# A change to a kernel

A Trainium2 kernel in raw Bass. Each change is traced through the code before it is run; then its result is given, and at the end why.

## The inputs

From the reference program:

~~~python
D_MODEL = 1024
BATCH = 1
SEQ = 256
DEPTH = 1
DEC_BATCH = 1
DEC_SEQ = 64
PAST_LEN = 256
CHUNK = 64
QBLOCK = 128
RMS_EPS = 1e-6
SSM_GROUPS = 32
SSM_GROUP_CH = 16
SSM_WIDTH = SSM_GROUPS * SSM_GROUP_CH
SSM_STATE = 64
DT_MIN = 0.001
DT_MAX = 0.1
MLA_HEADS = 8
QK_NOPE = 64
QK_ROPE = 32
QK_HEAD = QK_NOPE + QK_ROPE
V_HEAD = 64
Q_LORA = 384
KV_LORA = 256
ROPE_BASE = 10000.0
MLA_WIDTH = MLA_HEADS * V_HEAD
MEM_TOKENS = 256
MEM_HEADS = 4
MEM_HEAD = 128
MEM_WIDTH = MEM_HEADS * MEM_HEAD
N_BRANCHES = 3
IN_WIDTH = SSM_WIDTH + Q_LORA + KV_LORA + QK_ROPE + MEM_WIDTH + N_BRANCHES * D_MODEL
N_EXPERT_GROUPS = 4
EXPERTS_PER_GROUP = 8
N_EXPERTS = N_EXPERT_GROUPS * EXPERTS_PER_GROUP
TOP_K_IN_GROUP = 2
EXPERT_FF = 256
kernel_name = "hybrid_s5_mla_memxattn_hiermoe_stream_step"
~~~

The reference program's inputs, by name, type and shape:

~~~text
x_prompt: float32 [1, 256, 1024]
x_sample: float32 [1, 64, 1024]
cache_mla_ckv: float32 [1, 1, 256, 256]
cache_mla_kpe: float32 [1, 1, 256, 32]
cache_ssm_re: float32 [1, 1, 32, 64]
cache_ssm_im: float32 [1, 1, 32, 64]
cache_mem_k: float32 [1, 1, 256, 4, 128]
cache_mem_v: float32 [1, 1, 256, 4, 128]
mem_prompt: float32 [1, 256, 1024]
g_attn: float32 [1, 1024]
w_in: float32 [1, 1024, 4768]
ssm_a_re: float32 [1, 32, 64]
ssm_a_im: float32 [1, 32, 64]
ssm_log_dt: float32 [1, 32]
ssm_b_re: float32 [1, 32, 64, 16]
ssm_b_im: float32 [1, 32, 64, 16]
ssm_c_re: float32 [1, 32, 16, 64]
ssm_c_im: float32 [1, 32, 16, 64]
ssm_d: float32 [1, 512]
w_glu: float32 [1, 512, 2048]
g_qlat: float32 [1, 384]
w_uq: float32 [1, 384, 768]
g_kvlat: float32 [1, 256]
w_ukv: float32 [1, 256, 1024]
g_qn: float32 [1, 96]
g_kn: float32 [1, 96]
w_o_mla: float32 [1, 512, 1024]
g_mem: float32 [1, 1024]
w_mem_kv: float32 [1, 1024, 1024]
g_mqn: float32 [1, 128]
g_mkn: float32 [1, 128]
w_o_mem: float32 [1, 512, 1024]
w_out: float32 [1, 1024, 1024]
g_ffn: float32 [1, 1024]
w_rg: float32 [1, 1024, 4]
b_rg: float32 [1, 4]
w_re: float32 [1, 1024, 32]
b_re: float32 [1, 4, 8]
w_e1: float32 [1, 32, 1024, 256]
w_e3: float32 [1, 32, 1024, 256]
w_e2: float32 [1, 32, 256, 1024]
~~~

## The kernel

This version passes the check below. Parts that the changes do not touch are left out, as marked.

~~~python
import math
from contextlib import ExitStack
import numpy as np
import concourse.bass as bass
from concourse import mybir
F32 = mybir.dt.float32
I32 = mybir.dt.int32
ALU = mybir.AluOpType
ACT = mybir.ActivationFunctionType
AX = mybir.AxisListType
D = 1024
KD = D // 128
SEQ, DEC, PAST, MEMT = 256, 64, 256, 256
TOK = SEQ + DEC
TILES = [(0, 128), (128, 128), (256, 64)]
NT = len(TILES)
# ... lines 17 to 19 left out
H, NOPE, ROPE, QK, VH = 8, 64, 32, 96, 64
QL, KVL = 384, 256
MH, MD = 4, 128
EPS = 1e-6
SCALE_MLA = 1.0 / math.sqrt(QK)
SCALE_MEM = 1.0 / math.sqrt(MD)
NEG = -1e30
NG, EPG = 4, 8
NE, FF = NG * EPG, 256
B = 32
PAIRS, TEAM = NE // 2, 128 // B
TEAMS = NE // TEAM
NJ = (TOK - 1) // B
NOV = (2 * TOK - NE) // B
# ... lines 34 to 40 stand in the diff
C_U, C_QL, C_KV, C_QM, C_GATE = 0, 512, 896, 1184, 1696
DGROUPS = [(0, 3), (3, 3), (6, 2)]
OGROUPS = [(0, 6), (6, 2)]
# ... lines 44 to 79 left out
CHUNKS = [("u0", KD, 256), ("u1", KD, 256), ("qm0", KD, 256), ("qm1", KD, 256), ("mk0", KD, 256),
# ... lines 81 to 96 left out
CHUNK_NO = {c[0]: n for n, c in enumerate(CHUNKS)}
# ... lines 98 to 102 left out
KQ_UNITS = [("k", j, half) for j in range(5) for half in (0, 1)] + [("q", t, half) for t in range(NT) for half in (0, 1)]
NORM_LAG, KQ_LAG, KQ_BUFS = 1, 4, 5
RING = 5
STATES = 5
def across(unit):
    _, t, _, nh = unit
# ... lines 109 to 119 left out
def attention_order(units):
    last = len(units) - 1
# ... lines 122 to 159 left out
        for _ in range(n):
# ... lines 161 to 236 left out
    return out
TAIL = [("wout", 0, 0), ("wout", 1, 0), ("wout", 2, 0), ("wout", 0, 1), ("yT", 0), ("wout", 1, 1), ("route", 0),
        ("wout", 2, 1), ("wout", 2, 2), ("yT", 1), ("wout", 1, 2), ("route", 1), ("wout", 0, 2), ("yT", 2), ("route", 2)]
# ... lines 240 to 252 stand in the diff
def emptier(unit):
    if unit[0] in ("mem", "mla"):
        return "act"
    return "dve" if unit[0].startswith("out") else "act"
def units_in_order():
    out = [(("xT", t, g), ("dve", "act")[g]) for t in range(NT) for g in range(2)]
    out += [(("u", 0), "act"), ("par", "act")] + [(("u", m), "act") for m in range(1, 4)]
# ... lines 260 to 266 left out
UNITS = units_in_order()
UNIT_NO = {k: n for n, (k, _) in enumerate(UNITS)}
# ... lines 269 to 281 left out
NORMS = ([("x", t) for t in range(NT)] + [("m", t) for t in range(2)] + [("qm", t) for t in range(NT)]
# ... lines 283 to 286 left out
NORM_HEADS = {"x": 1, "m": 1, "ql": 1, "ck": 1, "qm": MH, "mk": MH, "kq": 4, "f": 1}
def norm_rows(key):
# ... lines 289 to 291 left out
    if kind == "kq":
        what, j, _ = KQ_UNITS[n]
        return KEYS[j][1] if what == "k" else TILES[j][1]
    return TILES[n][1]
class Steps:
    def __init__(self, eng, own):
        self.eng, self.own, self.count = eng, own, {}
    def mark(self, ins, sem=None, by=1):
# ... lines 300 to 303 left out
    def after(self, *marks):
        for sem, n in marks:
            self.eng.wait_ge(sem, n)
def build(nc, a, o, scratch):
    ctx = ExitStack()
    with ctx:
# ... lines 310 to 313 left out
        def place(at, *tensors):
            out = []
            for name, shape, *dt in tensors:
                out.append(nc.alloc_sbuf_tensor_at(name, shape, dt[0] if dt else F32, offset=at))
                at += size(shape, *dt)
            return out, at
        at0 = 16512
        (X0,), at1 = place(at0, ("X0", [128, NT, D]))
        (qT,), _ = place(at0, ("qT", [128, H, TOK]))
        (X,), _ = place(at0, ("X", [128, NT, D]))
        (cst, halves), at2 = place(at1, ("cst", [128, NCONST]), ("halves", [128, 4]))
        (sums, rstd, means), at3 = place(at2, ("sums", [128, len(NORMS), 4]), ("rstd", [128, len(NORMS), 4]), ("means", [128, len(NORMS), 4]))
        (hid, hidT, WG, tmp, rid_ov), _ = place(at2, ("hid", [128, 2, 128]), ("hidT", [128, 2, 128]), ("WG", [128, TOK]), ("tmp", [128, NT, 128]),
                                          ("rid_ov", [128, 2, NT]))
# ... lines 328 to 331 left out
        (bbar, btmp), _ = place(at4, ("bbar", [128, 2, GP, CH]), ("btmp", [128, 4, GP, CH]))
        (KQ, ropet), _ = place(at4, ("KQ", [128, KQ_BUFS, 4, QK]), ("ropet", [128, 2, 2, 4, ROPE]))
# ... lines 334 to 336 left out
        (h2,), _ = place(at4, ("h2", [128, NT, D]))
        (qlat, ckv), at6 = place(at5, ("qlat", [128, NT, QL]), ("ckv", [128, 5, KVL + ROPE]))
        (gateA,), _ = place(at5, ("gateA", [128, KD, TOK]))
        (Ek, ncmp, jcmp, cnt, tp), _ = place(
            at5, ("Ek", [128, 3, NT, NE]), ("ncmp", [128, NE, NJ]), ("jcmp", [128, 2, NT, NJ]), ("cnt", [128, 4, NE]),
            ("tp", [128, 2, NT, NE]))
        (yT,), _ = place(at5 + size([128, 2, D // 2]), ("yT", [128, KD, 128]))
        (yb, xg, S, Sg, xT), at_routes = place(at5, ("yb", [128, 2, D // 2]), ("xg", [128, D]), ("S", [128, NT, 128]), ("Sg", [128, NT, 128]),
                                               ("xT", [128, KD, 128]))
# ... lines 346 to 361 left out
        (mkT, qmT), _ = place(at8 + 22528, ("mkT", [128, 2, MH, MEMT]), ("qmT", [128, MH, TOK]))
        (ckT, qlT, V, kT), _ = place(at8, ("ckT", [128, 2, 576]), ("qlT", [128, 3, TOK]), ("V", [128, 5, 512]), ("kT", [128, H, 576]))
        (braw, bpad, craw, cpad), at10 = place(at9, ("braw", [128, 2, GP, CH]), ("bpad", [128, 2, GP, 2, CH]), ("craw", [128, 2, 4, ST]),
                                            ("cpad", [128, 2, 4, 2, ST]))
        (P, PT), _ = place(at9, ("P", [128, 3, 512]), ("PT", [128, 2, 512]))
# ... lines 367 to 371 left out
        (finrow,), _ = place(at11, ("finrow", [GP, 4, 128]))
        (hT, oTmem, oTmla), at13 = place(at12, ("hT", [128, KD, TOK]), ("oTmem", [128, 4, TOK]), ("oTmla", [128, 4, TOK]))
        (gsmall,), _ = place(at12 + size(hT.shape) + size(oTmem.shape), ("gsmall", [128, QL + KVL + 2 * QK + 2 * MD]))
# ... lines 375 to 379 left out
        (crossed1,), _ = place(late + size(uT.shape) + size(gelu.shape), ("crossed1", [128, 2, TOK]))
# ... lines 381 to 383 left out
        (s5raw, dtraw), _ = place(late + 10240, ("s5raw", [GP, 5, 128]), ("dtraw", [GP, 2]))
        E13, E2 = [None] * UPS, [None] * DOWNS
        at = at8
        for kind, n in (("up", 0), ("up", 1), ("down", 0), ("down", 1), ("up", 2), ("up", 3), ("down", 2), ("down", 3), ("down", 4)):
            if kind == "up":
# ... lines 389 to 398 stand in the diff
        ident = const("ident")
        rope = const("rope").rearrange("p (n c d) -> p n c d", n=3, c=2)
        g_ql = gsmall[:, 0:QL]
# ... lines 402 to 405 left out
        names = """x0_loaded x1_loaded x2_loaded x_again gx_loaded params_loaded ident_loaded const_loaded early_loaded warm_ready gains_loaded mem_loaded s5_loaded cache_loaded
            gffn_loaded router_loaded psum_full emptied_act emptied_dve sums_ready rstd_ready h_ready mem_ready
            s5_raw_ready s5_scaled s5_mag_ready s5_reduced s5_sin_ready s5_den s5_rden s5_padded s5_angles s5_trig turn_tables
# ... lines 409 to 417 stand in the diff
        down_loaded = [sem(f"down_loaded{i}") for i in range(DOWNS)]
        def bank(key):
            return PS[:, UNIT_NO[key] % RING, :]
        def emptied_at(n):
            who = UNITS[n][1]
            return s["emptied_" + who], sum(1 for _, w in UNITS[:n + 1] if w == who)
        def chunk(name, kt, cols):
            return W[SLOT_OF[CHUNK_NO[name]]][:, 0:kt * cols].rearrange("p (k n) -> p k n", k=kt)
        def chunk_view(name):
            _, kt, cols = CHUNKS[CHUNK_NO[name]]
# ... lines 428 to 466 left out
        def _(sp):
            st = Steps(sp, None)
            stored = []
            def store(dst, src):
                stored.append(st.mark(sp.dma_start(dst, src), s["stored"], 16))
            def load_chunk(n):
                if FORMER[n] is not None:
                    sp.wait_ge(s["psum_full"], UNIT_NO[LAST_USE[CHUNKS[FORMER[n]][0]]] + 1)
# ... lines 475 to 520 left out
            for t in range(2):
                sp.wait_ge(s["mk_ready"], t + 1)
                sp.wait_ge(*emptied_at(UNIT_NO["mv1", t]))
# ... lines 524 to 534 left out
            sp.wait_ge(s["psum_full"], UNIT_NO["mla", "S", len(MLA_UNITS) - 1] + 1)
            for t, (f, n) in enumerate(TILES):
                sp.dma_start(X[0:n, t, :], xp[f:f + n, :] if t < 2 else xs).then_inc(s["x_again"], 16)
# ... lines 538 to 542 left out
            def load_up(e):
                for k0, k1 in ((0, KD),) if e < NE - 1 else ((0, LAST_K), (LAST_K, KD)):
                    for n in range(2):
                        sp.dma_start(E13[e % UPS][:, n, k0:k1, :], e13_src[n][:, e, k0:k1, :])                            .then_inc(up_loaded[e % UPS] if k0 == 0 else s["last_up_loaded"], 16)
            def load_down(e):
                for j0, j1 in ((0, 2),) if e < NE - 1 else ((0, 1), (1, 2)):
                    sp.dma_start(E2[e % DOWNS][:, j0:j1, :], e2_src[:, e, j0:j1, :])                        .then_inc(down_loaded[e % DOWNS] if j0 == 0 else s["last_down_loaded"], 16)
            def done(key):
                sp.wait_ge(s["psum_full"], UNIT_NO[key] + 1)
# ... lines 552 to 570 left out
            load_down(2)
            load_chunk(CHUNK_NO["wout1"])
            load_chunk(CHUNK_NO["wout2"])
            load_down(3)
            load_down(4)
            sp.wait_ge(s["merged"], KD)
            load_down(5)
# ... lines 578 to 583 stand in the diff
                    sp.dma_start(E13[e][:, n], e13_src[n][:, e + UPS]).then_inc(up_loaded[e], 16)
            for p in range(PAIRS):
                ups, downs = (range(2 * p + n, min(2 * p + 2 + n, NE)) for n in (UPS, DOWNS))
                if p > 0 and ups:
                    sp.wait_ge(s["ab_full"], p + 1)
                    for e in ups:
                        if e != NE - 2:
                            load_up(e)
# ... lines 592 to 600 stand in the diff
                sp.wait_ge(s["y_mm"], PAIRS)
                with sp.Fori(0, OV_TEAMS) as i:
                    sp.wait_ge(s["ov_done"], i + 1)
                    for b in range(TEAM):
                        e = sp.value_load(ovi[0:1, bass.ds(TEAM * i + b, 1)], min_val=0, max_val=NE - 1)
                        for n in range(2):
                            sp.dma_start(E13[b][:, n, :, :], e13_src[n][:, bass.ds(e, 1), :, :].rearrange("p e k n -> p (e k) n"))\
                                .then_inc(s["ov_w"], 16)
                        sp.dma_start(E2[b][:], e2_src[:, bass.ds(e, 1), :, :].rearrange("p e k n -> p (e k) n")).then_inc(s["ov_w"], 16)
# ... lines 610 to 617 stand in the diff
        @block.tensor
        def _(pe):
            mm = nc.tensor.matmul
            def begin(key):
                n = UNIT_NO[key]
                if n >= RING:
                    pe.wait_ge(*emptied_at(n - RING))
# ... lines 625 to 631 left out
            def emptied(key):
                pe.wait_ge(*emptied_at(UNIT_NO[key]))
# ... lines 634 to 719 left out
            def s5_turn(q):
# ... lines 721 to 727 left out
                mm(PS[:, BU + 1, 0:TOK], wB[x:x + 32, 1, t, :], crossed(t)[x:x + 32], start=True, stop=True).then_inc(s["bu_full"], 1)
# ... lines 729 to 746 left out
            def attention(kind, units, step, m):
# ... lines 748 to 752 left out
                    _, t, h0, heads = units[m]
# ... lines 754 to 777 left out
                    else:
                        emptied((kind, "PT", m))
                        across_ = 1 if mem_ else 2
                        for i in range(heads // across_):
                            for b, rows_ in enumerate(kb):
                                for r in range(across_):
# ... lines 784 to 786 left out
                                    if mem_:
                                        values = mv[0:rows_, t // 2, b, MD * h:MD * h + MD]
                                    else:
                                        values = V[0:rows_, (0 if t < 2 else 2) + b, VH * h:VH * h + VH]
# ... lines 791 to 872 left out
            def route(t):
# ... lines 874 to 882 left out
            def first_ranks():
                pe.wait_ge(s["onehot_ready"], 1)
                pe.wait_ge(s["const_loaded"], 16)
                mm(PS[:, YB, 0:NE], const("upper"), both[:, 0, :], start=True, stop=True).then_inc(s["rank_full"], 1)
            def next_ranks():
                pe.wait_ge(s["onehot_ready"], 2)
                mm(PS[:, YB, NE:2 * NE], const("upper"), both[:, 1, :], start=True, stop=False)
                mm(PS[:, YB, NE:2 * NE], const("ones"), both[:, 0, :], start=False, stop=True).then_inc(s["rank_full"], 1)
                for t in range(NT - 1):
                    mm(PS[:, LAST_RANKS, 0:2 * NE], const("ones"), both[:, t:t + 1, :].broadcast_to([128, 2, NE]), start=(t == 0), stop=False)
            def last_ranks():
                pe.wait_ge(s["onehot_ready"], NT)
                mm(PS[:, LAST_RANKS, 0:NE], const("upper", DEC), both[0:DEC, 2, :], start=False, stop=False)
# ... lines 896 to 901 stand in the diff
            def rows_done(banks, full):
                for c in range(2):
                    for t in range(NT):
                        ins = tile_rows(banks, t, c)
                    ins.then_inc(full, 1)
# ... lines 907 to 919 stand in the diff
                    f, n = TILES[t]
                    token_major((kind, g, t), use(f"wout{g}"), 0, 128 * DGROUPS[g][1], mergedT, f, n, KD,
                                s["merged"] if (kind, g, t) == TAIL[0] else None)
                elif kind == "yT":
                    if which[0] == NT - 1:
                        choose_first(0, 0)
                    rows_turned(*which)
                    if which[0] == 1:
                        first_ranks()
                    if which[0] == NT - 1:
                        next_ranks()
# ... lines 931 to 977 stand in the diff
                    pe.wait_ge(up_loaded[e], 32)
                for m, (full, x_half) in enumerate(((s["first_gates"], True), (s["ab_full"], False))):
# ... lines 980 to 992 stand in the diff
                par = p % 2
# ... lines 994 to 1000 stand in the diff
                pe.wait_ge(s["ht_ready"], p + 1)
                if p > 0:
                    pe.wait_ge(s["y_dve"], p)
                    pe.wait_ge(s["y_act"], p)
                second = (s["last_down_loaded"], 16) if p == PAIRS - 1 else None
                down_products([(2 * p + n) % DOWNS for n in range(2)], p % 2, second).then_inc(s["y_mm"], 1)
            def down_products(slots, par, second=None):
                for j in range(2):
                    if j == 1 and second is not None:
                        pe.wait_ge(*second)
# ... lines 1011 to 1045 stand in the diff
                    up(p)
                if p > 0 and p % 2 == 0:
                    add_team(p // 2 - 1, range(3))
                elif p % 2 == 1 and p < PAIRS - 1:
                    choose(p // 2 + 1)
                hid_transpose(p)
# ... lines 1052 to 1080 stand in the diff
                        down_products([2 * h, 2 * h + 1], h).then_inc(s["ov_y_mm"], 1)
# ... lines 1082 to 1090 stand in the diff
            fn = nc.scalar.activation
            junk_at = [None] * 4
            def full(key):
                act.wait_ge(s["psum_full"], UNIT_NO[key] + 1)
                return bank(key)
            def empty(dst, src, func=ACT.Copy, **kw):
                return st.mark(fn(dst, src, func, **kw), s["emptied_act"])
# ... lines 1098 to 1126 left out
            def s5_functions():
                act.wait_ge(s["s5_scaled"], 1)
                fn(s5tmp[:, 2, :], s5tmp[:, 0, :], ACT.Exp).then_inc(s["s5_mag_ready"], 1)
                act.wait_ge(s["s5_reduced"], 1)
                fn(s5tmp[:, 5, :], s5tmp[:, 4, :], ACT.Sin).then_inc(s["s5_sin_ready"], 1)
                fn(s5tmp[:, 6, :], s5tmp[:, 4, :], ACT.Sin, scale=0.5).then_inc(s["s5_sin_ready"], 1)
# ... lines 1133 to 1180 left out
            def attention(kind, units, step, m):
# ... lines 1182 to 1190 left out
                _, nh = across(units[m])
# ... lines 1192 to 1199 left out
                if step == "S":
# ... lines 1201 to 1203 left out
                    scale = 1.0 if kind == "mla" and t < 2 else SCALE_MEM if kind == "mem" else SCALE_MLA
# ... lines 1205 to 1216 left out
            def query_latents(t):
                f, n = TILES[t]
                if t == 0:
                    act.wait_ge(s["stored"], 16 * 10)
# ... lines 1221 to 1256 left out
            def y_squared(t):
# ... lines 1258 to 1260 left out
                fn(gelu[:, t % 2, :], uT[:, t, :], ACT.Square).then_inc(s["y_square"], 1)
            def y_tanh(t):
                act.wait_ge(s["y_inner"], t + 1)
                fn(gelu[:, t % 2, :], gelu[:, t % 2, :], ACT.Tanh, scale=math.sqrt(2 / math.pi)).then_inc(s["y_tanh"], 1)
            run = {"mkT": memory_keys, "qmT": memory_queries, "qlT": query_latents, "ckT": key_latents, "kq": latents_up,
                   "kqT": heads_transposed, "s5T": s5_operand, "finals": last_states, "z0": y_squared, "z2": y_tanh}
            for kind, *which in MIDDLE:
# ... lines 1268 to 1271 left out
                elif kind.startswith("gate"):
                    if (kind, which[0]) == ("gateA", 0):
                        act.wait_ge(s["stored"], 16 * 10)
# ... lines 1275 to 1278 left out
            for d in range(KD):
                src = full(("glug", d))
                if d >= 2:
                    act.wait_ge(*emptied_at(UNIT_NO["gluv", d - 2]))
                empty(gsig[:, d % 2, :], src[:, 0:TOK], ACT.Tanh, scale=0.5)
            for t, (f, n) in enumerate(TILES):
                act.wait_ge(*emptied_at(UNIT_NO[LAST_WOUT[t]]))
                sumsq(("f", t), [X[0:n, t, :]])
                for g in range(2):
                    empty(yT[:, 4 * g:4 * g + 4, 0:n], full(("yT", t, g))[:, 0:4 * n].rearrange("p (k n) -> p k n", k=4))
            act.wait_ge(s["logits_in"], 1)
# ... lines 1290 to 1350 stand in the diff
            V_ = nc.vector
            def full(key):
                dve.wait_ge(s["psum_full"], UNIT_NO[key] + 1)
                return bank(key)
            def link(ins, sem_=None):
                st.after(st.mark(ins, sem_))
            def norm(key):
                dve.wait_ge(s["rstd_ready"], NORM_NO[key] + 1)
                return rstd[0:norm_rows(key), NORM_NO[key], 0:NORM_HEADS[key[0]]]
            def scaled_rows(dst, src, r, gain, ready):
                V_.scalar_tensor_tensor(dst, src, r, gain, ALU.mult, ALU.mult).then_inc(ready, 1)
# ... lines 1362 to 1374 left out
            def x_copy(t):
                f, n = TILES[t]
                src = full(("xT", t, 0))[:, 0:4 * n].rearrange("p (k n) -> p k n", k=4)
                st.mark(V_.tensor_tensor(hT[:, 0:4, f:f + n], src, gx[:, 0:4, None].broadcast_to([128, 4, n]), ALU.mult), s["emptied_dve"])
# ... lines 1379 to 1468 left out
            def attention(kind, units, step, m):
                unit0 = 0 if kind == "mem" else len(MEM_UNITS)
                w = soft[:, (unit0 + m) % 4]
                _, nh = across(units[m])
                if step == "R":
                    dve.wait_ge(*emptied_at(UNIT_NO[kind, "S", m]))
                    V_.reciprocal(w[:, 2, 0:nh], w[:, 1, 0:nh]).then_inc(s["sums_inverted"], 1)
                if step == "S":
# ... lines 1477 to 1480 left out
                    if kind == "mla" and t < 2:
                        mask = const(f"mask{t}")[0:n, None, :].broadcast_to([n, nh, nk])
                        link(V_.scalar_tensor_tensor(heads, heads, SCALE_MLA, mask, ALU.mult, ALU.add))
                        V_.tensor_reduce(w[:, 0, 0:nh], heads, AX.X, ALU.max, negate=True).then_inc(s["scores_max"], 1)
# ... lines 1485 to 1560 left out
            for d in range(KD):
# ... lines 1562 to 1565 left out
                if d == 0:
                    dve.wait_ge(*emptied_at(UNIT_NO["gateA", KD - 1]))
# ... lines 1568 to 1717 left out
            def overflow_teams():
# ... lines 1719 to 1722 left out
                V_.tensor_copy(ovi[:, 0:OV_TEAMS * TEAM], ovf[:, 1, :]).then_inc(s["ov_ready"], 1)
                filled, first = ovcmp[:, 0, 0:OV_TEAMS], ovcmp[:, 1, 0:1]
                link(V_.tensor_scalar(first, incl[0:1, NE - 1:NE], 128.0 / TEAM, None, ALU.mult))
                link(V_.tensor_tensor(filled, const("teams")[0:1, 0:OV_TEAMS], first.broadcast_to([1, OV_TEAMS]), ALU.is_lt))
                link(V_.tensor_reduce(first, filled, AX.X, ALU.add))
                V_.tensor_copy(ovi[:, OV_TEAMS * TEAM:], first).then_inc(s["ov_ready"], 1)
                st.mark(V_.tensor_scalar(rid_ov[:], rid, float(NE * B), None, ALU.subtract))
                dve.sem_inc(s["ov_done"], 1)
            def hidden(p):
# ... lines 1732 to 1738 stand in the diff
            def hid_copy(p):
                par = p % 2
# ... lines 1741 to 1752 stand in the diff
                dve.wait_ge(s["gated"], g)
# ... lines 1754 to 1789 stand in the diff
                    for t in range(NT):
                        first_places(t, x).then_inc(s["ov_step"], 1)
                    dve.wait_ge(s["ov_step"], OV_STEPS * i + 3)
                    for t in range(NT):
                        all_places(t, x).then_inc(s["ov_chosen"], 1)
                    for k in range(2):
                        for t in range(NT):
                            gated_places(k, t, x).then_inc(s["ov_step"], 1)
                    dve.wait_ge(s["ov_step"], OV_STEPS * i + 9)
                    all_gated().then_inc(s["ov_gated"], 1)
                    V_.tensor_scalar(rid_ov[:], rid_ov[:], 128.0, None, ALU.subtract).then_inc(s["ov_step"], 1)
                    for h in range(2):
# ... lines 1802 to 1819 stand in the diff
            g_ = nc.gpsimd
            def link(ins, sem_=None):
                st.after(st.mark(ins, sem_))
            def norms(first, last):
                for n in range(first, last):
                    key = NORMS[n]
                    rows_, heads = norm_rows(key), NORM_HEADS[key[0]]
# ... lines 1827 to 1834 left out
            pool.wait_ge(*emptied_at(UNIT_NO["par"]))
# ... lines 1836 to 1873 left out
            pool.wait_ge(s["psum_full"], UNIT_NO["xT", NT - 1, 1] + 1)
# ... lines 1875 to 1886 left out
            def turn_tables(q):
# ... lines 1888 to 1900 left out
                g_.tensor_copy(T[:, :, SEQ:TOK], T[:, :, 0:DEC]).then_inc(s["turn_tables"], 1)
# ... lines 1902 to 1935 left out
~~~

## The check

Each version is built for the chip and then run in the instruction-level simulator with its race detector on. The run must end, and the outputs must be finite and agree with the reference within bounds. A version can fail by a data race, a semaphore race, a deadlock, NaN or inf, wrong values, a read of memory that it has not written, or a refusal by the build. The simulator fills memory that was never written with NaN and refuses most reads of bytes that still belong to an earlier tile.

## Change 1, to the kernel above

~~~diff
--- before.py
+++ after.py
@@ -34,7 +34,7 @@
 NBLK = NE + NOV
 OV_TEAMS = -(-NOV // TEAM)
 FAR = 65536.0
-UPS, DOWNS = 7, 6
+UPS, DOWNS = 7, 7
 KEYS = [(0, 128), (128, 128), (256, 128), (384, 128), (512, 64)]
 KEY_OF_TILE = [0, 1, 4]
 POS_OF_KEY = [0, 1, 0, 1, 2]
@@ -240,13 +240,7 @@
 LAST_WOUT = [("wout", 2, 0), ("wout", 2, 1), ("wout", 0, 2)]
 SUMS = [(2, (0, 1)), (0, (0,)), (0, (1,)), (1, (0,)), (1, (1,))]
 LAST_K = 6
-ADDS = sum(len(cs) for _, cs in SUMS)
 OV_STEPS = 3 + 6 + 1 + 2
-def added_by(n):
-    return ADDS * (n // len(SUMS)) + sum(len(cs) for _, cs in SUMS[:n % len(SUMS) + 1])
-LAST_SUMS = len(SUMS) * (TEAMS - 1)
-def sum_bank(m):
-    return (6, 7, 0, 1, 2)[m - LAST_SUMS] if m >= LAST_SUMS else 6 + m % len(SUMS) % 2
 MIDDLE = middle()
 NOT_UNITS = ("turn_in", "turn_scan", "turn_back", "norm_qm", "norm_mk", "norm_kq", "norm_ql", "norm_ck",
              "z0", "z1", "z2", "z3", "last_y", "finals", "mem_shares", "mla_shares")
@@ -389,10 +383,15 @@
                 (E13[n],), at = place(at, (f"E13_{n}", [128, 2, KD, FF]))
             else:
                 (E2[n],), at = place(at, (f"E2_{n}", [128, 2, D]))
+        (E2[6],), _ = place(at0, ("E2_6", [128, 2, D]))
         (E2[5], E13[4], E13[5], E13[6]), at15 = place(late, ("E2_5", [128, 2, D]), *[(f"E13_{n}", [128, 2, KD, FF]) for n in (4, 5, 6)])
         PS = ctx.enter_context(nc.psum_tensor("PS", [128, 8, 512], F32))
-        BU, YB, FIRST_ROWS = 5, 7, 5
+        BU, YB = 5, 7
         LAST_RANKS = len(UNITS) % RING
+        AB, ROWS, Y = LAST_RANKS, 5, 6
+        HT = slice(256, 384)
+        SUM = dict(zip(SUMS, [UNIT_NO[key] % RING for key in (LAST_WOUT[NT - 1], ("yT", 2, 0), ("yT", 2, 1), ("route", 2))] + [YB]))
+        assert len({AB, ROWS, Y, *SUM.values()}) == 8
         def const(name, rows_=128):
             x, y = CONST[name] if name in CONST else EARLY[name]
             return (cst if name in CONST else early)[0:rows_, x:y]
@@ -409,9 +408,9 @@
             bu_full bu_free h_state y_full y_skipped y_square y_inner y_tanh z_ready finals_copied finals_full
             finals_out ql_ready ck_ready qm_ready mk_ready scores_max sums_inverted shares_ready kq_ready gcol_ready gcol_loaded merged h2_ready
             router_ready logits_in logits_exp onehot_ready rank_full chosen ov_ready gated rows_full rows_ready weights_full weights_ready xt_full xt_ready
-            ab_full tanh_ready hid_ready ht_full ht_ready y_mm y_dve y_act sum_full sum_added
+            ab_full tanh_ready hid_ready ht_full ht_ready y_mm y_dve y_act sum_full seeded rows_out_dve rows_out_act
             ov_w ov_chosen ov_gated ov_rows_full ov_rows_ready ov_weights_full ov_weights_ready ov_xt_full ov_xt_ready ov_ab ov_tanh ov_hid ov_ht_full ov_ht_ready ov_y_mm ov_y_dve ov_sum_full
-            ov_added ov_step ov_done stored pe_passed act_step dve_step pool_step dve_moe ov_half last_up_loaded last_down_loaded first_gates""".split()
+            ov_step ov_done stored pe_passed act_step dve_step pool_step dve_moe ov_half last_up_loaded last_down_loaded first_gates""".split()
         s = {n: sem(n) for n in names}
         chunk_loaded = [sem(f"chunk_loaded{i}") for i in range(WSLOTS)]
         up_loaded = [sem(f"up_loaded{i}") for i in range(UPS)]
@@ -578,6 +577,9 @@
             done(LAST_WOUT[NT - 1])
             for e in range(4, UPS):
                 load_up(e)
+            sp.wait_ge(s["seeded"], 1)
+            sp.wait_ge(s["h2_ready"], NT + 1)
+            load_down(DOWNS - 1)
             for n, (sem_, value) in enumerate(((s["first_gates"], 1), (s["ab_full"], 1))):
                 sp.wait_ge(sem_, value)
                 for e in range(2):
@@ -592,9 +594,13 @@
                 if downs:
                     sp.wait_ge(s["y_mm"], p + 1)
                 for e in downs:
-                    load_down(e)
+                    if e < NE - 2:
+                        load_down(e)
                 if NE - 2 in ups:
                     load_up(NE - 2)
+                if NE - 1 in downs:
+                    load_down(NE - 2)
+                    load_down(NE - 1)
             sp.wait_ge(s["ov_ready"], 2)
             teams = sp.value_load(ovi[0:1, OV_TEAMS * TEAM:], min_val=0, max_val=OV_TEAMS)
             with sp.If(teams > 0):
@@ -610,8 +616,9 @@
                 sp.wait_ge(s["ov_done"], OV_TEAMS + 1)
             for n, (t, cs) in enumerate(SUMS):
                 f, rows_ = TILES[t]
-                sp.wait_ge(s["sum_added"], added_by(len(SUMS) * (TEAMS - 1) + n))
                 dst = o["y_p"][f:f + rows_, :] if t < 2 else o["y_s"]
+                for c in cs:
+                    sp.wait_ge(s["rows_out_act" if c else "rows_out_dve"], (n + 1) // 2 + 1)
                 c0, c1 = 512 * cs[0], 512 * cs[-1] + 512
                 store(dst[:, c0:c1], X[0:rows_, t, c0:c1])
             st.after(stored[-1])
@@ -896,6 +903,14 @@
                 mm(PS[:, LAST_RANKS, NE:2 * NE], const("ones", DEC), both[0:DEC, 2, :], start=False, stop=True).then_inc(s["rank_full"], 1)
             def warming(out, cols):
                 mm(PS[:, out, 0:cols], ident, h2[:, 0, 0:cols], start=True, stop=True)
+            def seed(n):
+                t, cs = SUMS[n]
+                rows_ = TILES[t][1]
+                for c in cs:
+                    r = 64 * c if len(cs) > 1 else 0
+                    ins = mm(PS[r:r + rows_, SUM[SUMS[n]], :], ident[0:rows_, 0:rows_], X[0:rows_, t, 512 * c:512 * c + 512],
+                             start=True, stop=False)
+                return ins
             def tile_rows(banks, t, c):
                 n = TILES[t][1]
                 return mm(PS[:, banks + c, :], S[0:n, t, :], h2[0:n, t, 512 * c:512 * c + 512], start=(t == 0), stop=(t == NT - 1))
@@ -907,13 +922,15 @@
             def choose_first(t, c):
                 pe.wait_ge(s["chosen"], t + 1)
                 pe.wait_ge(s["h2_ready"], t + 1 + (c if t == NT - 1 else 0))
-                ins = tile_rows(FIRST_ROWS, t, c)
+                ins = tile_rows(ROWS, t, c)
                 if t == NT - 1:
                     ins.then_inc(s["rows_full"], 1)
             def choose(g):
                 pe.wait_ge(s["chosen"], g + NT)
-                pe.wait_ge(s["xt_ready"], 2 * g)
-                rows_done(0, s["rows_full"])
+                pe.wait_ge(s["weights_ready"], g)
+                pe.wait_ge(s["y_dve"], 2 * g - 1)
+                pe.wait_ge(s["y_act"], 2 * g - 1)
+                rows_done(ROWS, s["rows_full"])
             for kind, *which in TAIL:
                 if kind == "wout":
                     g, t = which
@@ -931,47 +948,47 @@
                         choose_first(0, 1)
                 else:
                     route(*which)
-            spare = UNIT_NO[LAST_WOUT[NT - 1]] % RING
             for c in range(2):
                 choose_first(1, c)
-            warming(spare, 512)
+            emptied(LAST_WOUT[NT - 1])
+            seed(0)
             last_ranks()
-            warming(spare, 512)
-            warming(spare, 256)
+            seed(1)
+            seed(2)
             for c in range(2):
                 choose_first(2, c)
-            warming(spare, 256)
+            emptied(("route", NT - 1))
+            seed(3)
+            seed(4).then_inc(s["seeded"], 1)
             pe.wait_ge(s["emptied_dve"], sum(1 for _, w in UNITS if w == "dve"))
             pe.wait_ge(s["emptied_act"], sum(1 for _, w in UNITS if w == "act"))
-            def row_transposes(full):
-                for k in range(KD):
-                    ins = nc.tensor.transpose(PS[:, k // 4, 128 * (k % 4):128 * (k % 4) + 128], xg[:, k::KD], ident)
-                    if k % 4 == 3:
-                        ins.then_inc(full, 1)
-            def x_transposes(g):
-                pe.wait_ge(s["rows_ready"], 2 * g + 2)
-                row_transposes(s["xt_full"])
+            def row_transposes(h, bank_, full):
+                for k in range(4):
+                    ins = nc.tensor.transpose(PS[:, bank_, 128 * k:128 * k + 128], xg[:, 4 * h + k::KD], ident)
+                ins.then_inc(full, 1)
+            def x_transposes(g, h):
+                if h == 0:
+                    pe.wait_ge(s["rows_ready"], 2 * g + 2)
+                elif g > 0:
+                    pe.wait_ge(s["xt_ready"], 2 * g + 1)
+                row_transposes(h, ROWS if g > 0 else ROWS + h, s["xt_full"])
             def weight_transposes(full):
                 for t, (f, n) in enumerate(TILES):
-                    ins = nc.tensor.transpose(PS[:, 7, f:f + n], Sg[0:n, t, :], ident[0:n, 0:n])
+                    ins = nc.tensor.transpose(PS[:, ROWS, f:f + n], Sg[0:n, t, :], ident[0:n, 0:n])
                 ins.then_inc(full, 1)
             def spread(g):
                 pe.wait_ge(s["gated"], g + 1)
-                if g > 0:
-                    pe.wait_ge(s["sum_added"], added_by(len(SUMS) * (g - 1) + 3))
                 weight_transposes(s["weights_full"])
             def up(p):
                 for e in (2 * p, 2 * p + 1):
                     pe.wait_ge(up_loaded[e % UPS], 32 * (e // UPS + 1))
                 pe.wait_ge(s["xt_ready"], 2 * (p // 2) + 1)
-                if p >= 2:
-                    pe.wait_ge(s["hid_ready"], p - 1)
                 for k in range(KD):
                     if k == 4:
                         pe.wait_ge(s["xt_ready"], 2 * (p // 2) + 2)
                     if (p, k) == (PAIRS - 1, LAST_K):
                         pe.wait_ge(s["last_up_loaded"], 32)
-                    ins = up_products(k, [(2 * p + n) % UPS for n in range(2)], 64 * (p % 2), p % 2)
+                    ins = up_products(k, [(2 * p + n) % UPS for n in range(2)], 64 * (p % 2))
                 ins.then_inc(s["ab_full"], 1)
             def first_up():
                 for e in range(2):
@@ -980,13 +997,13 @@
                     for k in range(KD):
                         if x_half and k % 4 == 0:
                             pe.wait_ge(s["xt_ready"], k // 4 + 1)
-                        ins = up_products(k, range(2), 0, 0, slice(m, m + 1))
+                        ins = up_products(k, range(2), 0, slice(m, m + 1))
                     ins.then_inc(full, 1)
-            def up_products(k, slots, place_, par, which=slice(0, 2)):
+            def up_products(k, slots, place_, which=slice(0, 2)):
                 for n, slot in enumerate(slots):
                     for j in range(2):
                         r = 64 * n + B * j
-                        ins = mm(PS[r:r + B, 2 + par, 128 * which.start:128 * which.stop], xT[:, k, place_ + B * n:place_ + B * n + B],
+                        ins = mm(PS[r:r + B, AB, 128 * which.start:128 * which.stop], xT[:, k, place_ + B * n:place_ + B * n + B],
                                  E13[slot][:, which, k, j::2], start=(k == 0), stop=(k == KD - 1))
                 return ins
             def hid_transpose(p):
@@ -994,7 +1011,7 @@
                 pe.wait_ge(s["hid_ready"], p + 1)
                 if p > 0:
                     pe.wait_ge(s["ht_ready"], p)
-                nc.tensor.transpose(PS[:, 4, 0:128], hid[:, par, :], ident).then_inc(s["ht_full"], 1)
+                nc.tensor.transpose(PS[:, AB, HT], hid[:, par, :], ident).then_inc(s["ht_full"], 1)
             def down(p):
                 for e in (2 * p, 2 * p + 1):
                     pe.wait_ge(down_loaded[e % DOWNS], 16 * (e // DOWNS + 1))
@@ -1011,35 +1028,32 @@
                     for c in range(2):
                         for n, slot in enumerate(slots):
                             r = 64 * c + B * n
-                            ins = mm(PS[r:r + B, 5, :], hidT[:, par, 64 * n + B * j:64 * n + B * j + B],
+                            ins = mm(PS[r:r + B, Y, :], hidT[:, par, 64 * n + B * j:64 * n + B * j + B],
                                      E2[slot][:, j, 512 * c:512 * c + 512], start=(j == 0), stop=(j == 1))
                 return ins
-            def sum_products(n):
-                t, cs = SUMS[n % len(SUMS)]
+            def sum_products(n, last=False):
+                t, cs = SUMS[n]
                 f, rows_ = TILES[t]
                 for c in cs:
                     r = 64 * c if len(cs) > 1 else 0
-                    ins = mm(PS[r:r + rows_, sum_bank(n), :], WG[:, f:f + rows_], yb[:, c, :], start=True, stop=True)
+                    ins = mm(PS[r:r + rows_, SUM[SUMS[n]], :], WG[:, f:f + rows_], yb[:, c, :], start=False, stop=last)
                 return ins
             def add_team(g, ns):
                 for n in ns:
-                    m = len(SUMS) * g + n
                     if n == 0:
                         pe.wait_ge(s["weights_ready"], g + 1)
                         pe.wait_ge(s["y_dve"], 2 * g + 2)
                         pe.wait_ge(s["y_act"], 2 * g + 2)
-                        if g > 0:
-                            pe.wait_ge(s["sum_added"], ADDS * g)
-                    if n >= 2 and m < LAST_SUMS:
-                        pe.wait_ge(s["sum_added"], added_by(m - 2))
-                    sum_products(m).then_inc(s["sum_full"], 1)
-            x_transposes(0)
+                    sum_products(n, g == TEAMS - 1).then_inc(s["sum_full"], 1)
+            x_transposes(0, 0)
+            x_transposes(0, 1)
             for p in range(PAIRS):
                 if p == PAIRS - 1:
                     pe.wait_ge(s["ov_ready"], 2)
                     teams = pe.value_load(ovi[0:1, OV_TEAMS * TEAM:], min_val=0, max_val=OV_TEAMS)
+                    pe.wait_ge(s["weights_ready"], TEAMS)
                     for _ in range(2):
-                        warming(0, 512)
+                        warming(ROWS, 512)
                 if p == 0:
                     first_up()
                 else:
@@ -1052,29 +1066,31 @@
                 if p > 0 and p % 2 == 0:
                     add_team(p // 2 - 1, range(3, len(SUMS)))
                 elif p % 2 == 1 and p < PAIRS - 1:
-                    x_transposes(p // 2 + 1)
+                    x_transposes(p // 2 + 1, 0)
                 if p % 2 == 0:
                     spread(p // 2)
                 down(p)
+                if p % 2 == 1 and p < PAIRS - 1:
+                    x_transposes(p // 2 + 1, 1)
             add_team(TEAMS - 1, range(len(SUMS)))
             with pe.If(teams > 0):
-                pe.wait_ge(s["sum_added"], ADDS * TEAMS)
                 with pe.Fori(0, OV_TEAMS) as i:
                     pe.wait_ge(s["ov_chosen"], NT * i + NT)
                     pe.sem_inc(s["pe_passed"], 1)
-                    rows_done(0, s["ov_rows_full"])
+                    rows_done(ROWS, s["ov_rows_full"])
                     pe.wait_ge(s["ov_rows_ready"], 2 * i + 2)
-                    row_transposes(s["ov_xt_full"])
+                    for h in range(2):
+                        row_transposes(h, ROWS + h, s["ov_xt_full"])
                     pe.wait_ge(s["ov_gated"], i + 1)
+                    pe.wait_ge(s["ov_xt_ready"], 2 * i + 2)
                     weight_transposes(s["ov_weights_full"])
-                    pe.wait_ge(s["ov_xt_ready"], 2 * i + 2)
                     pe.wait_ge(s["ov_w"], 16 * 3 * TEAM * i + 16 * 3 * TEAM)
                     for h in range(2):
                         for k in range(KD):
-                            ins = up_products(k, [2 * h, 2 * h + 1], 64 * h, h)
+                            ins = up_products(k, [2 * h, 2 * h + 1], 64 * h)
                         ins.then_inc(s["ov_ab"], 1)
                         pe.wait_ge(s["ov_hid"], 2 * i + h + 1)
-                        nc.tensor.transpose(PS[:, 4, 0:128], hid[:, h, :], ident).then_inc(s["ov_ht_full"], 1)
+                        nc.tensor.transpose(PS[:, AB, HT], hid[:, h, :], ident).then_inc(s["ov_ht_full"], 1)
                         pe.wait_ge(s["ov_ht_ready"], 2 * i + h + 1)
                         if h > 0:
                             pe.wait_ge(s["ov_y_dve"], 2 * i + h)
@@ -1082,9 +1098,7 @@
                     pe.wait_ge(s["ov_weights_ready"], i + 1)
                     pe.wait_ge(s["ov_y_dve"], 2 * i + 2)
                     for n in range(len(SUMS)):
-                        if n >= 2:
-                            pe.wait_ge(s["ov_added"], ADDS * i + added_by(n - 2))
-                        sum_products(n).then_inc(s["ov_sum_full"], 1)
+                        sum_products(n, True).then_inc(s["ov_sum_full"], 1)
         @block.scalar
         def _(act):
             st = Steps(act, s["act_step"])
@@ -1290,61 +1304,74 @@
             fn(ex4[:, 1], ex4[:, 0], ACT.Exp).then_inc(s["logits_exp"], 1)
             act.wait_ge(s["logits_in"], 2)
             fn(rs[:, 5, :], rs[:, 4, :], ACT.Exp).then_inc(s["logits_exp"], 1)
-            def copies(g, full, dst, ready, *after, banks=0):
-                for h in range(2):
-                    act.wait_ge(full, 2 * g + h + 1)
-                    for x in after if h == 0 else ():
-                        act.wait_ge(*x)
-                    fn(dst[:, 512 * h:512 * h + 512], PS[:, banks + h, :], ACT.Copy).then_inc(ready, 1)
             xT_flat = xT[:].rearrange("p k n -> p (k n)")
             def row_copies(g):
-                copies(g, s["rows_full"], xg, s["rows_ready"], *([(s["xt_full"], 2 * g)] if g > 0 else []),
-                       banks=0 if g > 0 else FIRST_ROWS)
-            def x_copies(g):
-                copies(g, s["xt_full"], xT_flat, s["xt_ready"], *([(s["ab_full"], 2 * g)] if g > 0 else []))
+                for h in range(2):
+                    act.wait_ge(s["rows_full"], 2 * g + h + 1)
+                    if g > 0 and h == 0:
+                        act.wait_ge(s["xt_full"], 2 * g)
+                    fn(xg[:, 512 * h:512 * h + 512], PS[:, ROWS + h, :], ACT.Copy).then_inc(s["rows_ready"], 1)
+            def x_copy(g, h):
+                act.wait_ge(s["xt_full"], 2 * g + h + 1)
+                if g > 0 and h == 0:
+                    act.wait_ge(s["ab_full"], 2 * g)
+                fn(xT_flat[:, 512 * h:512 * h + 512], PS[:, ROWS if g > 0 else ROWS + h, :], ACT.Copy).then_inc(s["xt_ready"], 1)
             def weight_copy(g):
                 act.wait_ge(s["weights_full"], g + 1)
                 if g > 0:
                     act.wait_ge(s["sum_full"], len(SUMS) * g)
-                fn(WG[:], PS[:, 7, 0:TOK], ACT.Copy).then_inc(s["weights_ready"], 1)
+                fn(WG[:], PS[:, ROWS, 0:TOK], ACT.Copy).then_inc(s["weights_ready"], 1)
             def gate(p):
                 par = p % 2
                 act.wait_ge(s["ab_full"], p + 1)
                 if p >= 2:
                     act.wait_ge(s["ht_full"], p - 1)
-                fn(hid[:, par, :], PS[:, 2 + par, 0:128], ACT.Tanh, scale=0.5).then_inc(s["tanh_ready"], 1)
+                fn(hid[:, par, :], PS[:, AB, 0:128], ACT.Tanh, scale=0.5).then_inc(s["tanh_ready"], 1)
             def y_copy(p):
                 act.wait_ge(s["y_mm"], p + 1)
                 if p == 0:
                     act.wait_ge(s["ov_ready"], 2)
                 if p >= 2 and p % 2 == 0:
                     act.wait_ge(s["sum_full"], len(SUMS) * (p // 2))
-                fn(yb[64 * (p % 2):64 * (p % 2) + 64, 1, :], PS[64:128, 5, :], ACT.Copy).then_inc(s["y_act"], 1)
+                fn(yb[64 * (p % 2):64 * (p % 2) + 64, 1, :], PS[64:128, Y, :], ACT.Copy).then_inc(s["y_act"], 1)
+            def rows_out(n):
+                t, cs = SUMS[n]
+                rows_ = TILES[t][1]
+                if 1 in cs:
+                    act.wait_ge(s["sum_full"], len(SUMS) * (TEAMS - 1) + n + 1)
+                    r = 64 * (len(cs) - 1)
+                    fn(X[0:rows_, t, 512:D], PS[r:r + rows_, SUM[SUMS[n]], :], ACT.Copy).then_inc(s["rows_out_act"], 1)
             row_copies(0)
-            x_copies(0)
+            for h in range(2):
+                x_copy(0, h)
             for p in range(PAIRS):
                 gate(p)
                 if p % 2 == 0:
                     weight_copy(p // 2)
                 elif p < PAIRS - 1:
                     row_copies(p // 2 + 1)
-                    x_copies(p // 2 + 1)
+                    x_copy(p // 2 + 1, 0)
                 y_copy(p)
+                if p % 2 == 1 and p < PAIRS - 1:
+                    x_copy(p // 2 + 1, 1)
             act.wait_ge(s["ov_ready"], 2)
             teams = act.value_load(ovi[0:1, OV_TEAMS * TEAM:], min_val=0, max_val=OV_TEAMS)
             with act.If(teams > 0):
                 with act.Fori(0, OV_TEAMS) as i:
                     act.wait_ge(s["ov_rows_full"], 2 * i + 2)
                     for h in range(2):
-                        fn(xg[:, 512 * h:512 * h + 512], PS[:, h, :], ACT.Copy).then_inc(s["ov_rows_ready"], 1)
+                        fn(xg[:, 512 * h:512 * h + 512], PS[:, ROWS + h, :], ACT.Copy).then_inc(s["ov_rows_ready"], 1)
                     act.wait_ge(s["ov_xt_full"], 2 * i + 2)
                     for h in range(2):
-                        fn(xT_flat[:, 512 * h:512 * h + 512], PS[:, h, :], ACT.Copy).then_inc(s["ov_xt_ready"], 1)
+                        fn(xT_flat[:, 512 * h:512 * h + 512], PS[:, ROWS + h, :], ACT.Copy).then_inc(s["ov_xt_ready"], 1)
                     act.wait_ge(s["ov_weights_full"], i + 1)
-                    fn(WG[:], PS[:, 7, 0:TOK], ACT.Copy).then_inc(s["ov_weights_ready"], 1)
+                    fn(WG[:], PS[:, ROWS, 0:TOK], ACT.Copy).then_inc(s["ov_weights_ready"], 1)
                     for h in range(2):
                         act.wait_ge(s["ov_ab"], 2 * i + h + 1)
-                        fn(hid[:, h, :], PS[:, 2 + h, 0:128], ACT.Tanh, scale=0.5).then_inc(s["ov_tanh"], 1)
+                        fn(hid[:, h, :], PS[:, AB, 0:128], ACT.Tanh, scale=0.5).then_inc(s["ov_tanh"], 1)
+                act.wait_ge(s["ov_done"], OV_TEAMS + 1)
+            for n in range(len(SUMS)):
+                rows_out(n)
         @block.vector
         def _(dve):
             st = Steps(dve, s["dve_step"])
@@ -1732,7 +1759,7 @@
                 dve.wait_ge(s["tanh_ready"], p + 1)
                 hidden_products(p % 2, s["dve_moe"], p, s["hid_ready"])
             def hidden_products(par, half, n, ready):
-                h, ab = hid[:, par, :], PS[:, 2 + par, :]
+                h, ab = hid[:, par, :], PS[:, AB, :]
                 V_.scalar_tensor_tensor(h, h, 1.0, ab[:, 0:128], ALU.add, ALU.mult).then_inc(half, 1)
                 dve.wait_ge(half, n + 1)
                 V_.tensor_tensor(h, h, ab[:, 128:256], ALU.mult).then_inc(ready, 1)
@@ -1741,12 +1768,12 @@
                 dve.wait_ge(s["ht_full"], p + 1)
                 if p >= 2:
                     dve.wait_ge(s["y_mm"], p - 1)
-                V_.tensor_copy(hidT[:, par, :], PS[:, 4, 0:128]).then_inc(s["ht_ready"], 1)
+                V_.tensor_copy(hidT[:, par, :], PS[:, AB, HT]).then_inc(s["ht_ready"], 1)
             def y_copy(p):
                 dve.wait_ge(s["y_mm"], p + 1)
                 if p >= 2 and p % 2 == 0:
                     dve.wait_ge(s["sum_full"], len(SUMS) * (p // 2))
-                V_.tensor_copy(yb[64 * (p % 2):64 * (p % 2) + 64, 0, :], PS[0:64, 5, :]).then_inc(s["y_dve"], 1)
+                V_.tensor_copy(yb[64 * (p % 2):64 * (p % 2) + 64, 0, :], PS[0:64, Y, :]).then_inc(s["y_dve"], 1)
             def next_team(g):
                 dve.wait_ge(s["rows_full"], 2 * g)
                 dve.wait_ge(s["weights_full"], g)
@@ -1754,36 +1781,23 @@
                 x = ridg[:, :, :, g:g + 1]
                 choose(x, range(NT))
                 weigh(x)
-            def sums_of(n):
-                t, cs = SUMS[n % len(SUMS)]
+            def rows_out(n):
+                t, cs = SUMS[n]
                 rows_ = TILES[t][1]
-                for c in cs:
-                    r = 64 * c if len(cs) > 1 else 0
-                    x = X[0:rows_, t, 512 * c:512 * c + 512]
-                    yield V_.tensor_tensor(x, x, PS[r:r + rows_, sum_bank(n), :], ALU.add)
-            def add_team(g, ns):
-                for n in ns:
-                    m = len(SUMS) * g + n
-                    dve.wait_ge(s["sum_full"], m + 1)
-                    for ins in sums_of(m):
-                        ins.then_inc(s["sum_added"], 1)
+                if 0 in cs:
+                    dve.wait_ge(s["sum_full"], len(SUMS) * (TEAMS - 1) + n + 1)
+                    V_.tensor_copy(X[0:rows_, t, 0:512], PS[0:rows_, SUM[SUMS[n]], :]).then_inc(s["rows_out_dve"], 1)
             for p in range(PAIRS):
                 if p % 2 == 1 and p < PAIRS - 1:
                     next_team(p // 2 + 1)
                 hidden(p)
-                if p > 0 and p % 2 == 0:
-                    add_team(p // 2 - 1, range(3))
                 hid_copy(p)
-                if p > 0 and p % 2 == 0:
-                    add_team(p // 2 - 1, range(3, len(SUMS)))
                 if p == 0:
                     overflow_teams()
                 y_copy(p)
             dve.wait_ge(s["ov_ready"], 2)
             teams = dve.value_load(ovi[0:1, OV_TEAMS * TEAM:], min_val=0, max_val=OV_TEAMS)
-            add_team(TEAMS - 1, range(len(SUMS)))
             with dve.If(teams > 0):
-                dve.wait_ge(s["sum_added"], ADDS * TEAMS)
                 with dve.Fori(0, OV_TEAMS) as i:
                     dve.wait_ge(s["ov_done"], i + 1)
                     x = rid_ov[:, :, :, None]
@@ -1802,18 +1816,16 @@
                         dve.wait_ge(s["ov_tanh"], 2 * i + h + 1)
                         hidden_products(h, s["ov_half"], 2 * i + h, s["ov_hid"])
                         dve.wait_ge(s["ov_ht_full"], 2 * i + h + 1)
-                        V_.tensor_copy(hidT[:, h, :], PS[:, 4, 0:128]).then_inc(s["ov_ht_ready"], 1)
+                        V_.tensor_copy(hidT[:, h, :], PS[:, AB, HT]).then_inc(s["ov_ht_ready"], 1)
                         dve.wait_ge(s["ov_y_mm"], 2 * i + h + 1)
-                        V_.tensor_copy(yb[64 * h:64 * h + 64, 0, :], PS[0:64, 5, :]).then_inc(s["ov_step"], 1)
-                        V_.tensor_copy(yb[64 * h:64 * h + 64, 1, :], PS[64:128, 5, :]).then_inc(s["ov_y_dve"], 1)
+                        V_.tensor_copy(yb[64 * h:64 * h + 64, 0, :], PS[0:64, Y, :]).then_inc(s["ov_step"], 1)
+                        V_.tensor_copy(yb[64 * h:64 * h + 64, 1, :], PS[64:128, Y, :]).then_inc(s["ov_y_dve"], 1)
                     dve.wait_ge(s["ov_step"], OV_STEPS * i + OV_STEPS)
                     dve.wait_ge(s["ov_y_dve"], 2 * i + 2)
-                    for n in range(len(SUMS)):
-                        dve.wait_ge(s["ov_sum_full"], len(SUMS) * i + n + 1)
-                        for ins in sums_of(n):
-                            ins.then_inc(s["ov_added"], 1)
-                    dve.wait_ge(s["ov_added"], ADDS * i + ADDS)
+                    dve.wait_ge(s["ov_sum_full"], len(SUMS) * i + len(SUMS))
                     dve.sem_inc(s["ov_done"], 1)
+            for n in range(len(SUMS)):
+                rows_out(n)
         @block.gpsimd
         def _(pool):
             st = Steps(pool, s["pool_step"])
~~~

### Trace

1. The diff in order.
- `DOWNS` goes 6 to 7. `added_by`, `sum_bank`, `ADDS` and `LAST_SUMS` go.
- `E2[6]` is placed at `at0`.
- Banks become `AB = LAST_RANKS`, `ROWS = 5`, `Y = 6`, and a `SUM` map of five banks; `HT` is columns 256:384.
- Semaphores `sum_added` and `ov_added` go; `seeded`, `rows_out_dve` and `rows_out_act` arrive.
- SP: new load of slot 6, last down loads reordered, new store waits.
- PE: `seed`, `choose`, halved `x_transposes`, `up_products` in one bank, accumulating `sum_products`, overflow body.
- ACT: halved copies, `rows_out`. DVE: adds removed, `rows_out` added.

2. Bank map. The last four units are wout(0,2), yT(2,0), yT(2,1) and route(2), so with `RING = 5` they use four different ring banks, and `len(UNITS) % 5` is the fifth. With 5, 6 and 7 that gives eight distinct banks, as the assert asks.

3. `SUM` has_written bits. `seed` uses `start=True, stop=False`, and every later `sum_products` uses `start=False`. Does a later `start` clear these bits? Apart from `sum_products`, after seeding PE writes only AB, 5 and 6. SUMS[0] seeds partitions 0:64 and 64:128 of one bank. The Trainium skill's page on PSUM says the clear covers bank × written quadrants, so the second seed leaves the first alone. A seed put through the PE with `start` is the form that page calls safe, and the bits stay set through the overflow trips.

4. Are the seeded banks free, and is X final? `emptied(LAST_WOUT[NT - 1])` precedes seed 0 and covers all X adds, since `emptied_dve` counts in order; ACT's `sumsq` relies on the same wait. Seeds 1 and 2 follow `last_ranks`, which waits `onehot_ready` 3. That needs route(2), which reads the yT copied out of those two banks. Seed 3 has `emptied(("route", NT - 1))`. Seed 4 overwrites the rank columns of bank 7 after `choose_first(2, c)` waited `chosen` 3; the choices for tiles 0 and 1 use those ranks. Whether DVE reads bank 7 again after `chosen` 3 stands in left-out lines.

5. AB is also `LAST_RANKS`, columns 0:64. `first_up` writes it after `xt_ready` 1, which descends from `chosen` 3. Could DVE still read the totals in columns 32:64 then? Those lines are left out, so this stays a risk without evidence.

6. AB between pairs. up(1) follows down(0), which waited `ht_ready` 1, and hid_transpose(0) waited `hid_ready` 1. Thus the ACT tanh, both DVE products and the HT copy have ended before up(1) starts. p = 8 and p = 15 run alike. The transpose comes after up(p) has ended, so cleared bits do no harm. In `first_up` the m = 1 start clears gate bits only once the gates are complete. Dropping the old `hid_ready` p-1 wait costs nothing.

7. Banks 5 and 6.
- x_transposes(0,0) and (0,1) follow `rows_ready` 2. first_up waits `xt_ready` 2 before spread(0) writes 5 and down(0) writes 6.
- At p = 1, choose(1) waits `weights_ready` 1 and both y counts 1, so 5 and 6 are free.
- x_transposes(1,0) waits `rows_ready` 4, which also frees 6 for down(1). x_transposes(1,1) waits `xt_ready` 3.
- up(2) waits `xt_ready` 4 before spread(1). At p = 13, choose(7) waits 7 and 13, the same pattern.
- `warming(ROWS, 512)` at p = 15 waits `weights_ready` 8.

8. Does the halving deadlock? ACT at p = 1 does gate, row_copies(1), x_copy(1,0), y_copy(1), x_copy(1,1). PE does choose, hid_transpose, half 0, down, half 1. Each ACT wait meets a PE step whose needs are already served; DVE runs hidden and hid_copy alongside. xT's old contents are guarded by `ab_full` 2 on the first half and by ACT order for the second. xg is guarded by `xt_full` 2g. No cycle.

9. WG and yb. weight_copy(g) waits `sum_full` 5g; both y_copies do so at even p. At p = 2 PE issues sums 0 to 2, transposes hid, issues 3 and 4, then spread and down. The counts reach 5 before either overwriting is needed.

10. E2_6 spans 2·1024·4 = 8192 bytes at 16512, over X tiles 0 and 1 of a 12288-byte tensor; `cst` is untouched. Do X readers remain when the load lands? SP waits `seeded` 1, the last seed, and `h2_ready` 4, the last normalised half; earlier PE reads are before seeded in PE order. At the end `rows_out` writes X after `sum_full` 36 or more, beyond the last use of slot 6, expert 27 in pair 13. Overflow uses slots 0 to 3.

11. Ring counts. Down loads in trip p are 2p+7 and 2p+8, into slots freed by pair p after `y_mm` p+1. At p = 11 that is 29, with 30 held back; at p = 12 `NE - 1 in downs` loads 30 and 31. Slot 2 was freed by expert 23 and slot 3 by 24. Slot 3 holds 3, 10, 17, 24, 31, so PE's 16·5 is met, and the split second half feeds `last_down_loaded` 16. The new SP wait on `seeded` needs no later SP load.

12. Overflow. rows_done into 5 and 6 follows `y_dve` and `y_act` 16, or `ov_y_dve` 2i+2 and `ov_weights_ready`. Weight transposes now follow `ov_xt_ready`, and AB for h = 1 follows `ov_ht_ready`. DVE waits `ov_sum_full` 5i+5 before `ov_done`, which closes WG and yb for the next trip. ACT waits `ov_done` OV_TEAMS+1 before rows_out; DVE passed the last `ov_sum_full` itself.

13. rows_out. DVE serves n = 0, 1, 3 and ACT n = 0, 2, 4. SP waits 1 for both, then dve 2, act 2, dve 3, act 3, and (n+1)//2+1 gives exactly those. Bank SUM[0] is read by DVE in partitions 0:64 and ACT in 64:128, different quadrants, which the Trainium skill's page on PSUM measures as clean. Other banks have one reader. X halves are disjoint.

14. Weighing: no printed line yields a fault. The riskiest accesses are first_up in the former rank bank and seed 4 in bank 7, closed as far as the print goes by `pe.wait_ge(s["chosen"], t + 1)` before both; late DVE reads of totals are the residual doubt. X under E2_6 is closed by `sp.wait_ge(s["seeded"], 1)` with the `h2_ready` wait. The forecast is a pass.

Verdict before the run: it passes the check (chance of passing: 75 in 100).

### Result

The version passed the check.

## Why change 1 passed

A near version failed with a data race:

~~~text
RaceCondition: Single-core race (core 0)
READ(X_51) without proper synchronization with prior op WRITE(X_51) which is DVE instruction #806, but this READ is only synchronized with DVE instructions through #805. The current op is SDMA packets on HWDGE queue of SP (qSPDynamicHW) engines 0,1,2,3,4,5,6,7,8,9,10,11,12,13,14,15 (#195 on engine 0).
Prior Instruction I-5979 : DVE TensorCopy wait:S[sum_full]>=37 out=[dt.float32@X_51_set:[[3072, 128], [1, 512]]] in=[dt.float32@PS_set+1024:[[4096, 128], [1, 512]]]  update:S[rows_out_dve]++1
[cut]
~~~

From that version to this one:

~~~diff
--- before.py
+++ after.py
@@ -619,5 +619,5 @@
                 dst = o["y_p"][f:f + rows_, :] if t < 2 else o["y_s"]
                 for c in cs:
-                    sp.wait_ge(s["rows_out_act" if c else "rows_out_dve"], n // 2 + 1)
+                    sp.wait_ge(s["rows_out_act" if c else "rows_out_dve"], (n + 1) // 2 + 1)
                 c0, c1 = 512 * cs[0], 512 * cs[-1] + 512
                 store(dst[:, c0:c1], X[0:rows_, t, c0:c1])
~~~

The final stores could most easily have broken. The change drops the single counter `sum_added` and splits the last writes of X between two engines. DVE's `rows_out` acts for n = 0, 1, 3. ACT's acts for n = 0, 2, 4. SP therefore needs DVE counts 1, 2, 3 and ACT counts 1, 2, 3 for those stores, and `(n + 1) // 2 + 1` gives 1, 2, 2, 3, 3 for n = 0 to 4, which is exactly that.

The near version had `n // 2 + 1`, giving 1, 1, 2, 2, 3. The ACT waits stay right, but n = 1 waits for DVE 1 instead of 2 and n = 3 for 2 instead of 3. The message shows the first: the DVE copy waiting on `sum_full` >= 37 is 5 * 7 + 1 + 1, so n = 1, columns 0:512 of tile 0. The store was ordered only through #805, one DVE instruction short of #806. The race at n = 3 follows from the code and is not named in the message.

The deciding rule comes from the code and the message: a store must be ordered after the copy that writes its bytes, here by waiting for the count that copy raises. On a chip the early store could send stale X; not run.

The trace in hindsight. The forecast was right. Step 13 decided it: "dve 2, act 2, dve 3, act 3" matches the formula and the membership tests in both `rows_out` functions, and the near version fails at that very count. Steps 4 and 5 rest partly on left-out lines: the DVE reads of the rank columns and totals, and the waits inside `route`. The pass settles those doubts for the simulator: no unordered access was reported on bank 7 or on AB. It settles nothing about a chip.

To carry over. When one completion counter is split over two engines that serve different items, list which items raise each counter and compare the waiter's formula with that list for every item, not only the first and last.
